# A change to a kernel

A Trainium2 kernel in raw Bass. Each change is traced through the code before it is run; then its result is given, and at the end why.

## The inputs

From the reference program:

~~~python
D_MODEL = 1024
BATCH = 1
SEQ = 512
DEPTH = 1
N_MEM = 256
CONV_CH = D_MODEL
CONV_WIDTH = 31
N_HEADS = 8
HEAD_DIM = D_MODEL // N_HEADS
ATTN_W = N_HEADS * HEAD_DIM
IDX_HEADS = 8
IDX_DIM = 64
TOPK_MAX = 256
Q_BLOCK = 128
X_HEADS = 4
X_HEAD_DIM = 128
X_W = X_HEADS * X_HEAD_DIM
D_FF = 4 * D_MODEL
EPS = 1e-6
IN_SIZES = (CONV_CH, CONV_CH, ATTN_W, ATTN_W, ATTN_W, IDX_HEADS * IDX_DIM, IDX_DIM, IDX_HEADS, D_MODEL, D_MODEL)
IN_WIDTH = sum(IN_SIZES)
ML_HEADS = 4
ML_QK = 64
ML_V = 128
ML_CONV = 4
ML_CHUNK = 64
MLA_HEADS = 8
MLA_NOPE = 64
MLA_ROPE = 32
MLA_V = 64
MLA_Q_RANK = 256
MLA_KV_RANK = 128
ROPE_THETA = 10000.0
D_FF_2 = 4 * D_MODEL
ML_WIDTH = ML_HEADS * ML_V
MLA_WIDTH = MLA_HEADS * MLA_V
MIX_WIDTH = ML_WIDTH + MLA_WIDTH
QK_COLS = 2 * ML_HEADS * ML_QK
GATE_COLS = 2 * ML_HEADS
IN_WIDTH_2 = QK_COLS + 2 * ML_WIDTH + GATE_COLS + MLA_Q_RANK + MLA_KV_RANK + MLA_ROPE
_drawn_inputs = setup_inputs
def setup_inputs(seed=0):
    out = dict(first_inputs(seed))
    for name, value in second_inputs(seed + 1).items():
        if name != "x":
            out[name + "_2"] = value
    return out
def setup_inputs(seed=0):
    import zlib
    import numpy as np
    out = dict(_drawn_inputs(seed))
    spreads = {}
    factors = {'norm_mix_g': 3.359,
     'b_gate': 8.0,
     'conv_ln_g': 5.128,
     'conv_ln_b': 5.342,
     'norm_x_g': 8.0,
     'norm_mem_g': 8.0,
     'conv_b_2': 15.195,
     'q_norm_2': 7.379,
     'kv_norm_2': 2.695,
     'norm_ffn_g': 4.187,
     'ml_head_norm_2': 7.511}
    for name, (base, spread) in spreads.items():
        noise = np.random.default_rng([zlib.crc32(name.encode()), seed]).standard_normal(out[name].shape)
        drawn = base * np.exp(spread * noise) if base else spread * noise
        out[name] = jnp.asarray(drawn.astype(out[name].dtype))
    for name, factor in factors.items():
        out[name] = (out[name] * factor).astype(out[name].dtype)
    return out
~~~

## The kernel

This version passes the check below. Parts that the changes do not touch are left out, as marked.

~~~python
from contextlib import ExitStack
import numpy as np
import concourse.bass as bass
from concourse import mybir
ALU = mybir.AluOpType
ACT = mybir.ActivationFunctionType
AX = mybir.AxisListType
F32 = mybir.dt.float32
F32R = mybir.dt.float32r
I32 = mybir.dt.int32
P = 128
D = 1024
KB = D // P
# ... lines 14 to 32 left out
MLA_V = 64
HALVES = 6
UPS = 4 * HALVES
BY_ORDER = ("L11", "S1", "S3", "S2", "L22", "L12", "S4")
SLOT = {name: n for n, name in enumerate(BY_ORDER)}
LEFT = ("L11", "L21", "L22", "L12")
SLOT["L21"] = SLOT["S1"]
M1, M5, M7, M6, M4, M2, M3 = range(7)
E1, O1, O2, T1, T3, T2, T4 = range(7)
PRODUCTS = 7
PARTS_DONE = 2 * PRODUCTS
WHOLE_STEPS = 7
def done_before(s, g):
    return (PARTS_DONE * HALVES + KB) * s + PARTS_DONE * g
def evac_before(s, g):
# ... lines 48 to 53 stand in the diff
    return (10 * HALVES + KB) * s + 10 * g
def b_at(s, j, n):
    g, p = j // 4, j // 2 % 2
    if evens_first(s, g):
        return b_before(s, g) + (2 * p + n if n <= 2 else 2 + 3 * p + n)
    return b_before(s, g) + 5 * p + n
def sum_at(s, j, n):
    g, p = j // 4, j // 2 % 2
    if evens_first(s, g):
        return 8 * (HALVES * s + g) + (p + n if n == 1 else 1 + 3 * p + n)
    return 8 * (HALVES * s + g) + 4 * p + n
RING = 4
AHEAD = 3
X_FILLED = (0, 2, 3, 5, 6, 7, 8, 9)
POOL_ADDS = (0, 2, 4)
# ... lines 69 to 71 left out
STAGES = [("V", 8), ("KI", 1), ("QI", 4), ("MK", 4), ("MV", 4), ("C", 16), ("G", 13), ("ATT", 16),
          ("GL", 3), ("AO", 8), ("CO", 8), ("MX", 8), ("QX", 4), ("OX", 4), ("FF1", 40), ("CQ", 2), ("CKV", 1),
          ("KR", 1), ("QK", 4), ("UQ", 2), ("UKV", 1), ("OA", 1), ("VM", 4), ("OM", 3), ("WO", 8), ("FF2", 40)]
CH = {}
_n = 0
for _name, _count in STAGES:
    CH[_name] = _n
    _n += _count
CHUNKS = _n
OUTS = [("V", 8), ("KI", 1), ("QI", 4), ("MK", 4), ("MV", 2), ("C", 16), ("G", 13), ("ATT", 16),
        ("GL", 3), ("AO", 8), ("CO", 8), ("MX", 8), ("QX", 4), ("OX", 8), ("FF1", 40), ("CQ", 2), ("CKV", 1),
        ("KR", 1), ("QK", 4), ("UQ", 8), ("UKV", 8), ("OA", 1), ("VM", 4), ("OM", 3), ("WO", 11), ("FF2", 44)]
# ... lines 84 to 88 left out
DVE_FROM = O["AO"]
# ... lines 90 to 126 left out
angles centred cn_hi_done cn_ready cn_scaled conv_done convact_ready cq_squared f_sq floors_done
# ... lines 128 to 136 left out
topk_step uq_out vm_rows wi_copied wi_turned x2_done x2_gained apart_hi apart_lo dn_sum dn_done dn_evac b_sum b_cast b_ready y_pool y_scaled y_written half_done half_rooted half_sums part_sq part_ssq qk_tanh post_tree post_sq first_w first_x
# ... lines 138 to 158 left out
def program(nc, stream, xT, memT, cols_in, consts_in, pos_in, out):
    with ExitStack() as ctx:
# ... lines 161 to 229 left out
        ff_t = at("ff_t", [P, 2, T], TMP0)
# ... lines 231 to 296 left out
        ps = [ctx.enter_context(nc.psum_tensor(f"bank{i}", [P, 512], F32)) for i in range(8)]
# ... lines 298 to 300 left out
        w_lo_done = sem("w_lo_done")
        chunk_done = sem("chunk_done")
        evac_act = sem("evac_act")
        evac_dve = sem("evac_dve")
# ... lines 305 to 311 left out
        sems = {n: sem(n) for n in SEMAPHORES.split()}
# ... lines 313 to 339 left out
        NAME = ("FF1", "FF2")
        def ff_chunk_at(s, j):
            return CH[NAME[s]] + j
        def ff_out_at(s, j):
            return O[NAME[s]] + j
        def up_bank(s, j):
            if s == 1 and j in (4, 5):
                return j + 2
            return ff_out_at(s, j) % RING
# ... lines 349 to 351 left out
        def _(sp):
# ... lines 353 to 366 left out
            def left(s, g, which):
                q = HALVES * s + g
                for name, last in zip(LEFT, (M1, M5, M4, M2)):
# ... lines 370 to 375 left out
                    else:
                        sp.wait_ge(chunk_done, CH["FF2"])
                    sp.dma_start(dn_raw[:, SLOT[name], :], stream[CHUNKS + 4 * q + LEFT.index(name)]
                                 ).then_inc(dn_landed[LEFT.index(name)], 16)
            with sp.Fori(1, CH["FF1"] // RING) as i:
# ... lines 381 to 385 left out
            for c in range(CH["FF1"] // RING * RING, CH["FF1"]):
                ring(c)
            left(0, 0, ("L11", "L21"))
            ring(CH["FF1"])
            left(0, 0, ("L22", "L12"))
            for c in range(CH["FF1"] + 1, CH["FF1"] + 4):
                ring(c)
            for g in range(HALVES):
                if g > 0:
                    left(0, g, LEFT)
                for j in range(4):
                    ring(CH["FF1"] + 4 * (g + 1) + j)
            for c in range(CH["FF1"] + UPS + 4, CH["FF2"] + 4):
                ring(c)
            left(1, 0, LEFT)
            for c in range(CH["FF2"] + 4, CH["FF2"] + 10):
                ring(c)
            left(1, 1, LEFT)
            for c in range(CH["FF2"] + 10, CH["FF2"] + 12):
                ring(c)
            for g in range(2, HALVES):
                left(1, g, LEFT)
                for j in range(4):
                    ring(CH["FF2"] + 4 * (g + 1) + j)
            for c in range(CH["FF2"] + UPS + 4, CHUNKS):
# ... lines 411 to 422 left out
        def _(pool):
            nc.gpsimd.memset(conv_in[:, :, 0:PAD], 0.0).then_inc(sems["pad_zeroed"], 1)
            def remainder(c, j):
                pool.wait_ge(w_hi_done, c + 1)
                nc.gpsimd.tensor_tensor(w_lo[:, j, :], w_raw[:, j, :], w_hi[:, j, :].bitcast(F32),
                                        ALU.subtract).then_inc(w_lo_done, 1)
            def late_rest(s, g):
                q = HALVES * s + g
                pool.wait_ge(sems["b_ready"], b_at(s, 4 * g + 2, 5))
                pool.wait_ge(sems["dn_sum"], 4 * q + 4)
                for name in ("S2", "L22", "L12", "S4"):
# ... lines 434 to 436 left out
                                            ).then_inc(sems["apart_lo"], 1)
            last = CH["FF2"] // RING
            mix = CH["WO"] // RING
            spare = slice(NOPE + ROPE, P)
            def first_remainder(half, done):
                t = slice(half * T, half * T + T)
                nc.gpsimd.tensor_tensor(w_lo[:, 0, t], w_raw[:, 0, t], w_hi[:, 0, t].bitcast(F32), ALU.subtract
                                        ).then_inc(done, 1)
            pool.wait_ge(sems["apart_hi"], 1)
            first_remainder(0, sems["apart_lo"])
            pool.wait_ge(w_hi_done, 1)
            first_remainder(1, w_lo_done)
            pool.wait_ge(w_lo_done, RING)
            with pool.Fori(1, CH["FF1"] // RING) as i:
                for j in range(RING):
# ... lines 452 to 461 stand in the diff
                remainder(c, c % RING)
            pool.wait_ge(sems["pv_done"], 4 * MLA_G)
            pool.wait_ge(w_lo_done, CH["CQ"] // RING * RING)
            nc.gpsimd.memset(qh[spare, :, :], 0.0).then_inc(sems["qk_rows_zeroed"], 1)
            pool.wait_ge(sems["qk_rows_zeroed"], 1)
            for c in range(CH["CQ"] // RING * RING, CH["OA"]):
                remainder(c, c % RING)
            pool.wait_ge(sems["cn_ready"], 3)
            pool.wait_ge(w_lo_done, CH["OA"])
            nc.gpsimd.memset(kh[spare, :, :], 0.0).then_inc(sems["qk_rows_zeroed"], 1)
            pool.wait_ge(sems["qk_rows_zeroed"], 2)
            for c in range(CH["OA"], CH["OM"]):
                remainder(c, c % RING)
            def second_residual(unit, steps):
# ... lines 476 to 494 left out
            for c in range(CH["OM"], CH["WO"] + 1):
                remainder(c, c % RING)
# ... lines 497 to 499 left out
            remainder(CH["WO"] + 1, 1)
# ... lines 501 to 503 left out
            remainder(CH["WO"] + 2, 2)
            ml_lo(2)
            remainder(CH["WO"] + 3, 3)
            ml_lo(3)
            with pool.Fori(mix + 1, last) as i:
                for j in range(RING):
                    remainder(RING * i + j, j)
            def post_add(h, j):
                t = slice(h * HT, h * HT + HT)
                pool.wait_ge(sems["post_scaled"], KB * h + j + 1)
                pool.wait_ge(sems["x2_done"], KB)
                nc.gpsimd.tensor_tensor(res[:, j, t], res[:, j, t], mixed[:, j, t], ALU.add
                                        ).then_inc(sems["post_added"], 1)
            remainder(CH["FF2"], 0)
            for j in range(1, KB):
                post_add(0, j)
            pool.wait_ge(w_lo_done, CH["FF2"] + 3)
# ... lines 521 to 529 stand in the diff
            for g in range(2, HALVES):
                for c in range(CH["FF2"] + 4 * g, CH["FF2"] + 4 * g + 4):
                    remainder(c, c % RING)
                late_rest(1, g)
            for c in range(CH["FF2"] + UPS, CHUNKS):
                remainder(c, c % RING)
            for h in range(2):
                t = slice(h * HT, h * HT + HT)
                for j in POOL_ADDS:
                    pool.wait_ge(sems["y_scaled"], h * KB + j + 1)
                    nc.gpsimd.tensor_tensor(y_out[:, j, t], ffy[:, j, t], res[:, j, t], ALU.add
                                            ).then_inc(sems["y_pool"], 1)
        @block.tensor
        def _(pe):
            def mm(o, l, r, start=True, stop=True):
# ... lines 545 to 549 left out
            def bank_free(o, first=None):
                if (o if first is None else first) >= DVE_FROM + RING:
                    pe.wait_ge(evac_dve, o - RING + 1 - DVE_FROM)
                elif first is not None or RING <= o <= DVE_FROM:
                    pe.wait_ge(evac_act, o - RING + 1)
            def chunk(c, slot, o, bank, hi, lo, width=T, ready=None, base=0, first=None, ks=range(KB)):
                if ks[0] == 0:
                    pe.wait_ge(w_lo_done, c + 1)
                    if o is not None:
                        bank_free(o, first)
                for k in ks:
                    if ready is not None:
# ... lines 562 to 577 left out
            def token_major(c0, o0, blocks, hi, lo, ready=None, base=0, beside=None, first=0):
                for t in range(first, RING):
                    slot = (c0 + t) % RING
                    for b in range(blocks):
                        if beside is not None:
                            beside(t, b)
                        if b == 0:
                            pe.wait_ge(w_lo_done, c0 + t + 1)
                        if t == 0:
                            bank_free(o0 + b)
                        for kk in range(2):
                            k = 2 * t + kk
                            if ready is not None and b == 0:
# ... lines 591 to 600 left out
            def stat(n, bank, parts, width=T):
                for k, (s, v, part) in enumerate(parts):
                    if s is not None:
# ... lines 604 to 606 left out
            def token_scales(squares, src, n, part=None, last=None):
                if part in (None, 0):
                    pe.wait_ge(*squares)
                    if last is not None:
                        pe.wait_ge(*last[0])
                    for tb in range(TB):
                        b = slice(tb * P, (tb + 1) * P)
                        m = mm(ps[STAT][:, tb:tb + 1], src[:, b], ones[:, 0:1], True, last is None)
                        if last is not None:
# ... lines 616 to 622 left out
            def attend(G0, n_heads, score, value, hook=None):
# ... lines 624 to 650 left out
                for n in range(n_units):
                    if n + 2 < n_units:
                        scores(n + 2)
                    if hook is not None:
# ... lines 655 to 666 left out
            def first_values():
# ... lines 668 to 673 left out
                for kk in range(2):
                    w = slice(kk * T, (kk + 1) * T)
                    pe.wait_ge(w_lo_done if kk else sems["apart_lo"], 1)
# ... lines 677 to 712 left out
            def mem_values(t, b):
                c, o = CH["MV"] + t, O["MV"] + b
                if b == 0:
                    pe.wait_ge(w_lo_done, c + 1)
# ... lines 717 to 769 left out
            pe.wait_ge(evac_act, DVE_FROM)
# ... lines 771 to 778 left out
            def xq_chunk(h, ks=range(KB)):
                if ks[0] == 0:
                    last = O["QX"] + (h - RING if h < XH - 1 else 0)
                    pe.wait_ge(evac_dve, last + 1 - DVE_FROM)
# ... lines 783 to 791 left out
            def x_score(G, qb, o):
                h = G - X_G
                pe.wait_ge(evac_dve, O["QX"] + h + 1 - DVE_FROM)
# ... lines 795 to 798 left out
            for j in range(XH):
                c = CH["OX"] + j
                pe.wait_ge(w_lo_done, c + 1)
# ... lines 802 to 813 left out
            def ff_up(s, j, ks=range(KB), ready=None, base=0):
                c, o = ff_chunk_at(s, j), ff_out_at(s, j)
                g = j // 4
                if g > 0 and ks[0] == 0 and up_bank(s, j) < RING:
                    pe.wait_ge(sems["dn_evac"], evac_before(s, min(g, HALVES) - 1) + 2 * (M4 + 1))
                chunk(c, c % RING, o if up_bank(s, j) < RING else None, up_bank(s, j), a_hi, a_lo, T, ready, base, ks=ks)
# ... lines 820 to 823 left out
                    o = ps[banks[h]][:, :]
                    for p in range(2):
                        t = slice(h * P, h * P + P)
                        xh, xl = f7_hi[:, p, x, t], f7_lo[:, p, x, t]
                        wh, wl = dn_top[n][:, p * T:p * T + T], dn_rest[:, n, p * T:p * T + T]
                        mm(o, xh, wh, p == 0, False)
                        mm(o, xh, wl, False, False)
                        m = mm(o, xl, wh, False, p == 1)
                    m.then_inc(sems["dn_done"], 1)
            def ff_down(s, g, norm=None):
                last, evac = 4 * g + 2, evac_before(s, g)
                if g > 0:
                    pe.wait_ge(sems["dn_evac"], evac_before(s, g - 1) + 2 * (M2 + 1))
                pe.wait_ge(sems["b_ready"], b_at(s, last, 1))
                product(s, g, M1, E1, (4, 5))
# ... lines 839 to 851 stand in the diff
                if norm is not None:
                    pe.wait_ge(sems["stat_root"], 9)
                product(s, g, M6, T2, (2, 3))
                pe.wait_ge(sems["dn_evac"], evac + 2 * (M7 + 1))
                product(s, g, M4, T4, (0, 1))
                pe.wait_ge(sems["dn_evac"], evac + 2 * (M1 + 1))
                pe.wait_ge(sems["b_ready"], b_at(s, last, 5))
                product(s, g, M2, O1, (4, 5))
                pe.wait_ge(sems["dn_evac"], evac + 2 * (M5 + 1))
                product(s, g, M3, O2, (6, 7))
            def turn_block(s, i):
                if i == 0:
                    pe.wait_ge(sems["dn_evac"], evac_before(s, HALVES) + WHOLE_STEPS)
                if i >= RING:
                    pe.wait_ge(sems["dn_evac"], added_at(s, i - RING))
# ... lines 867 to 870 left out
            def ff_last(s, downs):
# ... lines 872 to 876 left out
                for j in range(UPS + KB, UPS + KB + downs):
                    c, o = ff_chunk_at(s, j), ff_out_at(s, j)
# ... lines 879 to 910 left out
            for t in range(2):
                c = CH["UQ"] + t
                pe.wait_ge(w_lo_done, c + 1)
# ... lines 914 to 926 left out
            pe.wait_ge(w_lo_done, c + 1)
# ... lines 928 to 941 left out
            def turn_gates():
                pe.wait_ge(evac_dve, O["VM"] - DVE_FROM)
# ... lines 944 to 950 left out
            def values_step(tb, k):
                c, o = CH["VM"] + k // 2, O["VM"] + tb
                if tb == 0 and k % 2 == 0:
                    pe.wait_ge(w_lo_done, c + 1)
                if k == 0:
                    pe.wait_ge(evac_dve, o - DVE_FROM)
# ... lines 957 to 966 left out
            def gate_step(j, k):
                c, o = CH["OM"] + j, O["OM"] + j
                if k == 0:
                    pe.wait_ge(evac_dve, o - DVE_FROM)
# ... lines 971 to 978 left out
            def ml_step(h, st):
# ... lines 980 to 989 left out
                if 4 <= st < 4 + TB:
# ... lines 991 to 993 left out
                    if h == 0:
                        pe.wait_ge(evac_dve, O["VM"] + jb + 1 - DVE_FROM)
# ... lines 996 to 1053 left out
            pe.wait_ge(evac_dve, O["OA"] - DVE_FROM)
# ... lines 1055 to 1075 left out
            def wo_step(j, i):
                c, o, k = CH["WO"] + j, O["WO"] + j, order[i]
                if i == 0:
                    pe.wait_ge(w_lo_done, c + 1)
                    if j == 0:
                        pe.wait_ge(evac_dve, O["WO"] - DVE_FROM)
# ... lines 1082 to 1102 left out
            def wo_part(n, ks=range(KB)):
                j, a, b = WO_PARTS[n]
                c, o = CH["WO"] + j, O["WO"] + WO_WHOLE + n
                if ks[0] == 0:
                    if a == 0:
                        pe.wait_ge(w_lo_done, c + 1)
# ... lines 1109 to 1138 left out
            def up_half(j, h, k):
                c, o = CH["FF2"] + j, O["FF2"] + j
                t = slice(h * HT, h * HT + HT)
                if h == 0 and k == 0:
                    pe.wait_ge(w_lo_done, c + 1)
                    bank_free(o)
                pe.wait_ge(sems["hg_ready"], KB * (3 + h) + k + 1)
                m = three(ps[o % RING][:, t], w_slot(w_hi, c % RING, k), w_slot(w_lo, c % RING, k),
                          a_hi[:, k, t], a_lo[:, k, t], k == 0, k == KB - 1)
                if h == 1 and k == KB - 1:
                    m.then_inc(chunk_done, 1)
            for j in range(2):
                for k in range(3):
                    up_half(j, 0, k)
            for k in range(3, KB):
                up_half(0, 0, k)
                up_half(1, 0, k)
                if k == 3:
                    wo_sums(1)
            for k in range(KB):
# ... lines 1159 to 1166 stand in the diff
                mm(ps[2][:, :], ones, mixed[:, 0, :]).then_inc(sems["post_summed"], 1)
            ff_up(1, 3)
            ff_up(1, 4)
            ff_up(1, 5)
            ff_down(1, 0, norm_pre_mlp)
            ff_up(1, 6)
            ff_up(1, 7)
            ff_down(1, 1)
            for g in range(2, HALVES):
                for j in range(4 * g, 4 * g + 4):
                    ff_up(1, j)
                ff_down(1, g)
            ff_last(1, WHOLE)
            def end_part(n, ks=range(KB)):
                j, a, b = PARTS[n]
                c, o = CHUNKS - KB + j, O["FF2"] + UPS + KB + n
                if ks[0] == 0:
                    if a == 0:
                        pe.wait_ge(w_lo_done, c + 1)
# ... lines 1186 to 1220 left out
        def _(act):
# ... lines 1222 to 1228 left out
            def round_to(c):
                while rounded[0] <= min(c + AHEAD, CHUNKS - 1):
                    n = rounded[0]
                    round_chunk(n, n % RING, n // RING + 1)
                    rounded[0] += 1
            def root(n, dst, bank, scale, width=T, sums=None):
                if sums is None:
# ... lines 1236 to 1239 left out
            def empty(c, o, dst, rows=slice(0, P), width=T, row_block=None):
                if row_block is None:
# ... lines 1242 to 1245 left out
            def attend(G0, n_heads, hook=None, after=None):
# ... lines 1247 to 1268 left out
                for n in range(n_units):
                    if hook is not None:
# ... lines 1271 to 1276 left out
                    if after is not None:
# ... lines 1278 to 1343 left out
            for n in range(3 * IDX_HEADS):
# ... lines 1345 to 1348 left out
                A.activation(relu[:, n % 2, 0:(qb + 1) * P], ps[6 + n % 2][:, 0:(qb + 1) * P], ACT.Relu,
# ... lines 1350 to 1396 left out
            act.wait_ge(evac_act, DVE_FROM)
# ... lines 1398 to 1427 left out
            def residual(e, hset, i, gain, dst_hi, done, src=None, gain_g=None):
                src = res if src is None else src
                act.wait_ge(*done)
                if dst_hi is not None:
# ... lines 1432 to 1435 left out
                if gain_g is not None:
# ... lines 1437 to 1439 left out
            for j in range(KB):
                round_to(CH["MX"] + j)
                residual(0, 0, j, col("norm_x_g", j), b_hi, (evac_dve, O["MX"] + j + 1 - DVE_FROM))
# ... lines 1443 to 1449 left out
            for j in range(KB):
                round_to(CH["OX"] + j // 2)
                residual(1, 1, j, col("norm_ffn_g", j), a_hi, (evac_dve, O["OX"] + j + 1 - DVE_FROM))
            round_to(CH["FF1"])
            def top(s, g, *names):
                q = HALVES * s + g
                for name in names:
                    n = SLOT[name]
                    if name in LEFT:
                        act.wait_ge(dn_landed[LEFT.index(name)], LANDED_X + 16 * (q + 1))
                    else:
                        act.wait_ge(sems["dn_sum"], 4 * q + {"S3": 1, "S1": 2, "S2": 3, "S4": 4}[name])
                    if g > 0:
                        act.wait_ge(sems["dn_done"], done_before(s, g - 1) + 2 * (n + 1))
                    else:
# ... lines 1465 to 1470 stand in the diff
                A.activation(ff_f[:, j % 4, :], ff_t[:, j % 2, :], ACT.Square).then_inc(sems["f_sq"], 1)
            def even_casts(s, j):
                f, p = 32 * s + j, j // 2 % 2
                act.wait_ge(sems["f_sq"], f + 1)
                if j >= 4:
                    act.wait_ge(sems["dn_done"], done_before(s, j // 4))
                A.copy(f7_hi[:, p, E1, :], ff_f[:, j % 4, 0:HT]).then_inc(sems["b_cast"], 1)
                act.wait_ge(sems["b_sum"], sum_at(s, j, 1))
                A.copy(f7_hi[:, p, T1, :], t1_of(p)).then_inc(sems["b_cast"], 1)
            def odd_casts(s, j):
                f, p = 32 * s + j, j // 2 % 2
                act.wait_ge(sems["b_sum"], sum_at(s, j, 2))
                A.copy(f7_hi[:, p, T3, :], comb[:, 1, :]).then_inc(sems["b_cast"], 1)
                act.wait_ge(sems["b_sum"], sum_at(s, j, 4))
                A.copy(f7_hi[:, p, T2:T4 + 1, :], comb[:, 2:4, :]).then_inc(sems["b_cast"], 1)
                act.wait_ge(sems["f_sq"], f + 1)
                A.copy(f7_hi[:, p, O1:O2 + 1, :], ff_f[:, j % 4, :].rearrange("p (h t) -> p h t", h=2)
                       ).then_inc(sems["b_cast"], 1)
            def ff_half(s, g):
                j = 4 * g
                square_up(s, j)
                even_casts(s, j)
                top(s, g, "S2", "L22")
                square_up(s, j + 1)
                odd_casts(s, j + 1)
                top(s, g, "L12", "S4")
                square_up(s, j + 2)
                even_casts(s, j + 2)
                square_up(s, j + 3)
                odd_casts(s, j + 3)
                round_to(ff_chunk_at(s, j + 7) - AHEAD)
            def ff_last(s, last, beside=None, downs=KB):
                for j in range(UPS, UPS + KB + downs):
                    if beside is not None:
                        beside(j - UPS)
                    round_to(ff_chunk_at(s, j))
                    o, i = ff_out_at(s, j), j - UPS
                    if i < KB:
                        f = 32 * s + j
                        act.wait_ge(evac_dve, o + 1 - DVE_FROM)
                        if i >= 2:
                            act.wait_ge(sems["b_ready"], b_before(s, HALVES) + i - 1)
                        A.activation(ff_f[:, i % 2, :], ff_t[:, i % 2, :], ACT.Square).then_inc(sems["f_sq"], 1)
                        act.wait_ge(sems["f_sq"], f + 1)
                        A.copy(b_hi[:, i, :], ff_f[:, i % 2, :]).then_inc(sems["b_cast"], 1)
                    else:
                        last(i - KB, o)
            rr = slice(NOPE, NOPE + ROPE)
            def rotary(j):
                if j == 0:
                    act.wait_ge(sems["dn_done"], done_before(0, HALVES))
                    act.wait_ge(sems["gains_ready"], 2)
                    act.dma_start(posi[:, :], pos_in.to_broadcast([P, T])).then_inc(sems["late_landed"], 16)
                if j == KB + 5:
# ... lines 1525 to 1535 stand in the diff
            odd_casts(0, 1)
            square_up(0, 3)
            top(0, 0, "L22")
            odd_casts(0, 3)
            top(0, 0, "L12", "S4")
            round_to(CH["FF1"] + 7 - AHEAD)
            for g in range(1, HALVES):
                top(0, g, "L11", "S1", "S3")
                ff_half(0, g)
            ff_last(0, lambda i, o: residual(
                2, 2, i, g2g[:, i:i + 1], a_hi, (evac_dve, o + 1 - DVE_FROM), gain_g=col("norm_final_g", i)),
                rotary)
            round_to(CH["CQ"])
            root(4, rstd[:, :], STAT, 1.0 / D)
# ... lines 1550 to 1553 left out
            for i in range(3):
                act.wait_ge(evac_dve, O["CQ"] + i + 1 - DVE_FROM)
                A.activation(cq_sq[:, i, :], cq[:, i, :], ACT.Square).then_inc(sems["cq_squared"], 1)
                round_to(CH["CQ"] + 1 + i)
            act.wait_ge(evac_dve, O["KR"] + 1 - DVE_FROM)
# ... lines 1559 to 1580 left out
            def open_gate(j):
                act.wait_ge(evac_dve, (O["OA"] if j == 0 else O["OM"] + j - 1) + 1 - DVE_FROM)
# ... lines 1583 to 1692 left out
            for j in range(WO_WHOLE):
                round_to(CH["WO"] + j)
                residual(3, None, j, None, None, (evac_dve, O["WO"] + j + 1 - DVE_FROM), src=mixed)
            def wo_square(n):
                j, a, b = WO_PARTS[n]
                act.wait_ge(evac_dve, O["WO"] + WO_WHOLE + n + 1 - DVE_FROM)
# ... lines 1699 to 1722 left out
            round_to(CH["FF2"] - AHEAD)
# ... lines 1724 to 1728 left out
            round_to(CH["FF2"] + 1 - AHEAD)
# ... lines 1730 to 1736 left out
            round_to(CH["FF2"] + 2 - AHEAD)
            post_row(0, 6)
            half_root(1, 2, STAT)
            post_row(0, 7)
            for j in range(LATE_SQUARES, KB):
                post_square(0, j)
            round_to(CH["FF2"])
            for j in range(KB):
                post_row(1, j)
            top(1, 0, "L11")
            square_up(1, 0)
            square_up(1, 1)
            even_casts(1, 0)
            top(1, 0, "S1")
            round_to(CH["FF2"] + 1)
            square_up(1, 2)
# ... lines 1753 to 1767 stand in the diff
            square_up(1, 6)
            top(1, 1, "S3")
            even_casts(1, 6)
            odd_casts(1, 5)
            top(1, 1, "S2")
            square_up(1, 7)
            odd_casts(1, 7)
            top(1, 1, "L22", "L12", "S4")
            round_to(CH["FF2"] + 11 - AHEAD)
            for g in range(2, HALVES):
                top(1, g, "L11", "S1", "S3")
                ff_half(1, g)
            def end_square(n):
                j, a, b = PARTS[n]
                act.wait_ge(evac_dve, O["FF2"] + UPS + KB + n + 1 - DVE_FROM)
# ... lines 1783 to 1794 left out
        def _(dve):
# ... lines 1796 to 1814 left out
            def attend(G0, n_heads, hook=None):
# ... lines 1816 to 1836 left out
                for n in range(n_units):
# ... lines 1838 to 1842 left out
                    if hook is not None:
# ... lines 1844 to 1859 left out
            def weights_lo(c):
                j = c % RING
                dve.wait_ge(w_hi_done, c + 1)
                dve.wait_ge(w_lo_done, c)
                V.tensor_tensor(w_lo[:, j, :], w_raw[:, j, :], w_hi[:, j, :].bitcast(F32), ALU.subtract
                                ).then_inc(w_lo_done, 1)
            for k in range(KB):
                if k >= 2 and k % 2 == 0:
                    weights_lo(k // 2)
# ... lines 1869 to 1979 left out
            def tap(j, k, acc, start=None, out=None):
                u, w = conv_in[:, j, k:k + T], col("conv_w", j * TAPS + k)
                out = acc if out is None else out
# ... lines 1983 to 1985 left out
                else:
                    dve.wait_ge(sems["tap_done"], latest[j])
                    m = V.scalar_tensor_tensor(out=out, in0=u, scalar=w, in1=acc if start is None else start,
# ... lines 1989 to 2013 left out
            def ln_add(k, src):
                dve.wait_ge(sems["ln_added"], k - 1 + (KB - 1) * (src is ln_sq))
# ... lines 2016 to 2070 left out
            for j in range(KB):
# ... lines 2072 to 2074 left out
                dve.wait_ge(evac_dve, O["CO"] + j + 1 - DVE_FROM)
# ... lines 2076 to 2094 left out
            def accumulate(o, t, i, own=True):
                if own:
                    dve.wait_ge(evac_dve, o - DVE_FROM)
# ... lines 2098 to 2121 left out
            def left_sum(s, g, name):
                q = HALVES * s + g
                base = done_before(s, g - 1)
                def slot(name):
                    return dn_raw[:, SLOT[name], :]
                def landed(name):
                    dve.wait_ge(dn_landed[LEFT.index(name)], LANDED_X + 16 * (q + 1))
                if name == "S3":
                    landed("L11")
                    landed("L21")
                    if g > 0:
                        dve.wait_ge(sems["dn_done"], base + 2 * (M7 + 1))
                    ins = V.tensor_tensor(slot("S3"), slot("L11"), slot("L21"), ALU.subtract)
                elif name == "S1":
                    landed("L22")
                    dve.wait_ge(sems["dn_sum"], 4 * q + 1)
                    ins = V.tensor_tensor(slot("S1"), slot("L21"), slot("L22"), ALU.add)
                elif name == "S2":
                    if g > 0:
                        dve.wait_ge(sems["dn_done"], base + 2 * (M6 + 1))
                    dve.wait_ge(sems["dn_sum"], 4 * q + 2)
                    ins = V.tensor_tensor(slot("S2"), slot("S1"), slot("L11"), ALU.subtract)
                else:
                    landed("L12")
                    if g > 0:
                        dve.wait_ge(sems["dn_done"], base + 2 * (M3 + 1))
                    dve.wait_ge(sems["dn_sum"], 4 * q + 3)
                    ins = V.tensor_tensor(slot("S4"), slot("L12"), slot("S2"), ALU.subtract)
                ins.then_inc(sems["dn_sum"], 1)
            def early_rest(s, g, name):
                q, n = HALVES * s + g, SLOT[name]
                dve.wait_ge(sems["apart_hi"], APART + PRODUCTS * q + n + 1)
                dve.wait_ge(sems["apart_lo"], APART + PRODUCTS * q + n)
                dve.wait_ge(sems["dn_sum"], 4 * q + 3)
                V.tensor_tensor(dn_rest[:, n, :], dn_raw[:, n, :], dn_top[n].bitcast(F32), ALU.subtract
# ... lines 2157 to 2163 stand in the diff
            def even_block(s, j):
                f, p = 32 * s + j, j // 2 % 2
                block_f = ff_f[:, j % 4, :]
                dve.wait_ge(sems["f_sq"], f + 1)
                if j >= 4:
                    dve.wait_ge(sems["b_ready"], b_at(s, j - 4, 5))
                V.tensor_tensor(t1_of(p), block_f[:, HT:T], block_f[:, 0:HT], ALU.subtract
                                ).then_inc(sems["b_sum"], 1)
            def even_lo(s, j):
                p = j // 2 % 2
                dve.wait_ge(sems["b_cast"], b_at(s, j, 1))
                V.tensor_tensor(f7_lo[:, p, E1, :], ff_f[:, j % 4, 0:HT], f7_hi[:, p, E1, :].bitcast(F32), ALU.subtract
                                ).then_inc(sems["b_ready"], 1)
                dve.wait_ge(sems["b_cast"], b_at(s, j, 2))
                V.tensor_tensor(f7_lo[:, p, T1, :], t1_of(p), f7_hi[:, p, T1, :].bitcast(F32), ALU.subtract
                                ).then_inc(sems["b_ready"], 1)
            def odd_block(s, j):
                f, p = 32 * s + j, j // 2 % 2
                even_f, odd_f = ff_f[:, (j - 1) % 4, :], ff_f[:, j % 4, :]
                dve.wait_ge(sems["f_sq"], f + 1)
# ... lines 2184 to 2221 left out
            def ff_half(s, g):
                j = 4 * g
                left_sum(s, g, "S4")
                evict_up(s, j)
                early_rest(s, g, "L11")
                even_block(s, j)
                even_lo(s, j)
                early_rest(s, g, "S1")
                evict_up(s, j + 1)
                odd_block(s, j + 1)
                early_rest(s, g, "S3")
                evict_up(s, j + 2)
                even_block(s, j + 2)
                even_lo(s, j + 2)
                evict_up(s, j + 3)
                odd_block(s, j + 3)
                take_products(s, g)
            def ff_whole(s):
                top, end = slice(0, 2), slice(2, 4)
# ... lines 2241 to 2244 left out
                whole(0, ytok[:, top, low], a1[:, :, :])
# ... lines 2246 to 2248 left out
                whole(5, ytok[:, top, high], u2[:, :, :])
# ... lines 2250 to 2264 left out
            def ff_last(s, dst, last, beside=None, downs=KB):
                for j in range(UPS, UPS + KB + downs):
                    o, i = ff_out_at(s, j), j - UPS
                    if beside is not None:
                        beside(i)
                    dve.wait_ge(chunk_done, ff_chunk_at(s, j) + 1)
                    bank = ps[o % RING][:, :]
                    if i < KB:
                        f = 32 * s + j
                        dve.wait_ge(sems["f_sq"], f - 1)
                        V.scalar_tensor_tensor(out=ff_t[:, i % 2, :], in0=bank, scalar=0.0, in1=rstd[:, :],
# ... lines 2276 to 2283 left out
                    else:
                        if i == KB:
                            dve.wait_ge(sems["dn_evac"], added_at(s, KB - 1))
                        dve.wait_ge(evac_dve, o - DVE_FROM)
# ... lines 2288 to 2310 left out
                    dst, turn_off, off = ((sinT, 0.0, 0.0), (cosT, 0.25, float(np.pi / 2)))[j - KB - 1]
                    n = 2 + 6 * (j - KB - 1)
                    stepwise(V.tensor_scalar(kq, ang, 1.0 / TWO_PI, turn_off, ALU.mult, ALU.add), n + 1)
                    stepwise(V.tensor_scalar(kq, kq, ROUND, ROUND, ALU.add, ALU.subtract), n + 2)
                    src = ang
                    for i, part in enumerate((PI_HI, PI_MID, PI_LO)):
                        stepwise(V.scalar_tensor_tensor(out=dst, in0=kq, scalar=-part, in1=src, op0=ALU.mult,
                                                        op1=ALU.add), n + 3 + i)
                        src = dst
                    stepwise(V.tensor_scalar(dst, dst, off, PI_SAFE, ALU.add, ALU.min), n + 6)
                    V.tensor_scalar(dst, dst, -PI_SAFE, None, ALU.max).then_inc(sems["angles"], 1)
                if j == 2 * KB - 1:
                    dve.wait_ge(sems["sines"], 2)
                    V.tensor_scalar(sinT, sinT, con("misc", 1, SIGN_COL), None, ALU.mult
                                    ).then_inc(sems["rope_step"], 1)
# ... lines 2326 to 2345 stand in the diff
            for g in range(1, HALVES):
                left_sum(0, g, "S3")
                left_sum(0, g, "S1")
                left_sum(0, g, "S2")
                ff_half(0, g)
            ff_whole(0)
            ff_last(0, res, last_ff1, rotary)
            rt = ssq
            inverse(4, rstd[:, :])
            V.tensor_tensor(sq[:, 0, :], rstd[:, :], rstd[:, :], ALU.mult).then_inc(sems["rt_step"], 1)
            dve.wait_ge(sems["rt_step"], 1)
            dve.wait_ge(sems["stat_ready"], 6)
            V.scalar_tensor_tensor(out=sq[:, 0, :], in0=ps[5][:, :], scalar=1.0 / D, in1=sq[:, 0, :],
                                   op0=ALU.mult, op1=ALU.mult).then_inc(sems["rt_step"], 1)
            inverse(5, sq[:, 0, :])
# ... lines 2361 to 2377 left out
            def qk_tap(pair, k):
                for e, j in enumerate((pair, pair + 2)):
                    if k == 0:
                        dve.wait_ge(evac_dve, O["QK"] + j + 1 - DVE_FROM)
# ... lines 2382 to 2421 left out
            for t in range(2):
# ... lines 2423 to 2428 left out
                dve.wait_ge(evac_dve, o + 2 - DVE_FROM)
# ... lines 2430 to 2654 left out
            weights_lo(CH["FF2"] + 1)
# ... lines 2656 to 2661 left out
            post_split(0, 3)
            wo_add(4)
            post_scale(0, 6)
            post_split(0, 4)
            post_scale(0, 7)
            post_split(0, 5)
            weights_lo(CH["FF2"] + 2)
            post_split(0, 6)
            post_split(0, 7)
            half_spread(1, 2)
            post_scale(1, 0)
            post_scale(1, 1)
            for j in range(2, KB):
                post_scale(1, j)
                post_split(1, j - 2)
# ... lines 2677 to 2708 stand in the diff
            left_sum(1, 1, "S2")
            even_block(1, 4)
# ... lines 2711 to 2723 stand in the diff
                left_sum(1, g, "S3")
                left_sum(1, g, "S1")
                left_sum(1, g, "S2")
                ff_half(1, g)
                if g == 2:
                    dve.wait_ge(sems["stat_root"], 9)
                    V.reciprocal(rstd[:, :], rstd[:, :]).then_inc(sems["rstd_ready"], 1)
                    dve.wait_ge(sems["rstd_ready"], 11)
            ff_whole(1)
            def add_part(n):
                _, a, b = PARTS[n]
                if n in LAST_PART:
                    return
                dve.wait_ge(sems["part_sq"], len(WO_PARTS) + n + 1)
                if n == 0:
# ... lines 2739 to 2743 left out
            def end_out(n):
                j, a, b = PARTS[n]
                o = O["FF2"] + UPS + KB + n
# ... lines 2747 to 2750 left out
                dve.wait_ge(evac_dve, o - DVE_FROM)
# ... lines 2752 to 2923 left out
~~~

## The check

Each version is built for the chip and then run in the instruction-level simulator with its race detector on. The run must end, and the outputs must be finite and agree with the reference within bounds. A version can fail by a data race, a semaphore race, a deadlock, NaN or inf, wrong values, a read of memory that it has not written, or a refusal by the build. The simulator fills memory that was never written with NaN and refuses most reads of bytes that still belong to an earlier tile.

## Change 1, to the kernel above

~~~diff
--- before.py
+++ after.py
@@ -48,6 +48,8 @@
     return (PARTS_DONE * HALVES + WHOLE_STEPS + 1 + 2 * KB) * s + PARTS_DONE * g
 def added_at(s, i):
     return evac_before(s, HALVES) + WHOLE_STEPS + 1 + (2 - s) * (i + 1)
+def act_max(s, j):
+    return j < 4 * (s + 1)
 def evens_first(s, g):
     return g == 0 or s == 1 and g == 1
 def b_before(s, g):
@@ -452,10 +454,10 @@
                     remainder(RING * i + j, j)
             for c in range(CH["FF1"] // RING * RING, CH["FF1"] + 3):
                 remainder(c, c % RING)
-            pool.wait_ge(sems["dn_sum"], 4)
-            remainder(CH["FF1"] + 3, (CH["FF1"] + 3) % RING)
             for g in range(HALVES):
                 late_rest(0, g)
+                if g == 0:
+                    pool.wait_ge(w_lo_done, CH["FF1"] + 4)
                 for c in range(CH["FF1"] + 4 * (g + 1), CH["FF1"] + 4 * (g + 2)):
                     remainder(c, c % RING)
             for c in range(CH["FF1"] + UPS + 4, CH["CQ"] // RING * RING):
@@ -521,9 +523,8 @@
             remainder(CH["FF2"] + 3, 3)
             for j in range(1, KB):
                 post_add(1, j)
-            remainder(CH["FF2"] + 4, 0)
-            remainder(CH["FF2"] + 5, 1)
             late_rest(1, 0)
+            pool.wait_ge(w_lo_done, CH["FF2"] + 6)
             remainder(CH["FF2"] + 6, 2)
             remainder(CH["FF2"] + 7, 3)
             late_rest(1, 1)
@@ -839,13 +840,12 @@
                 if g > 0:
                     pe.wait_ge(sems["dn_evac"], evac)
                 elif s == 1:
+                    norm()
                     pe.wait_ge(evac_dve, ff_out_at(1, 6) - DVE_FROM)
                 else:
                     pe.wait_ge(sems["stat_root"], 4)
                 pe.wait_ge(sems["b_ready"], b_at(s, last, 2))
                 product(s, g, M5, T1, (6, 7))
-                if norm is not None:
-                    norm()
                 pe.wait_ge(sems["b_ready"], b_at(s, last, 3))
                 product(s, g, M7, T3, (0, 1))
                 pe.wait_ge(sems["b_ready"], b_at(s, last, 4))
@@ -1159,8 +1159,11 @@
                 if k == 1:
                     wo_scales(1)
                 up_half(2, 0, k)
-            for k in range(KB):
+            for k in range(5):
                 for j in range(3):
+                    up_half(j, 1, k)
+            for j in range(3):
+                for k in range(5, KB):
                     up_half(j, 1, k)
             def norm_pre_mlp():
                 pe.wait_ge(sems["post_tree"], 6)
@@ -1465,6 +1468,12 @@
                         act.wait_ge(chunk_done, CH[NAME[s]])
                     A.copy(dn_top[n], dn_raw[:, n, :]).then_inc(sems["apart_hi"], 1)
             def square_up(s, j):
+                if act_max(s, j):
+                    act.wait_ge(chunk_done, ff_chunk_at(s, j) + 1)
+                    if 32 * s + j >= 2:
+                        act.wait_ge(sems["f_sq"], 32 * s + j - 1)
+                    act.wait_ge(evac_dve, ff_out_at(s, j) - DVE_FROM)
+                    A.activation(ff_t[:, j % 2, :], ps[up_bank(s, j)][:, :], ACT.Relu).then_inc(evac_dve, 1)
                 act.wait_ge(evac_dve, ff_out_at(s, j) + 1 - DVE_FROM)
                 if j >= 4:
                     act.wait_ge(sems["b_ready"], b_at(s, j - 4, 5))
@@ -1525,11 +1534,13 @@
                     act.wait_ge(sems["angles"], 2)
                     A.activation(ropet[:, 1, :], ropet[:, 1, :], ACT.Sin).then_inc(sems["sines"], 1)
                     A.activation(ropet[:, 0, :], ropet[:, 0, :], ACT.Sin).then_inc(sems["sines"], 1)
-            top(0, 0, "L11", "S1", "S3")
+            top(0, 0, "L11")
             square_up(0, 0)
             even_casts(0, 0)
+            top(0, 0, "S1")
+            square_up(0, 1)
+            top(0, 0, "S3")
             root(3, rstd[:, :], 6, 1.0 / D)
-            square_up(0, 1)
             square_up(0, 2)
             even_casts(0, 2)
             top(0, 0, "S2")
@@ -1753,15 +1764,15 @@
             even_casts(1, 2)
             round_to(CH["FF2"] + 2)
             top(1, 0, "S3")
+            square_up(1, 3)
             odd_casts(1, 1)
             top(1, 0, "S2")
-            square_up(1, 3)
+            square_up(1, 4)
+            round_to(CH["FF2"] + 4)
+            square_up(1, 5)
             odd_casts(1, 3)
             root(9, rstd[:, :], 2, 1.0 / D, sums=(sems["post_summed"], 1))
             top(1, 0, "L22", "L12", "S4")
-            square_up(1, 4)
-            square_up(1, 5)
-            round_to(CH["FF2"] + 4)
             top(1, 1, "L11")
             even_casts(1, 4)
             top(1, 1, "S1")
@@ -2157,7 +2168,10 @@
                                 ).then_inc(sems["apart_lo"], 1)
             def evict_up(s, j):
                 f = 32 * s + j
+                if act_max(s, j):
+                    return
                 dve.wait_ge(chunk_done, ff_chunk_at(s, j) + 1)
+                dve.wait_ge(evac_dve, ff_out_at(s, j) - DVE_FROM)
                 if f >= 2:
                     dve.wait_ge(sems["f_sq"], f - 1)
                 V.tensor_scalar(ff_t[:, j % 2, :], ps[up_bank(s, j)][:, :], 0.0, None, ALU.max).then_inc(evac_dve, 1)
@@ -2326,20 +2340,17 @@
             dve.wait_ge(sems["gains_ready"], 2)
             left_sum(0, 0, "S3")
             left_sum(0, 0, "S1")
+            even_block(0, 0)
             left_sum(0, 0, "S2")
-            left_sum(0, 0, "S4")
-            evict_up(0, 0)
-            even_block(0, 0)
             even_lo(0, 0)
             early_rest(0, 0, "L11")
-            evict_up(0, 1)
-            evict_up(0, 2)
+            weights_lo(CH["FF1"] + 3)
+            early_rest(0, 0, "S1")
             even_block(0, 2)
             even_lo(0, 2)
-            early_rest(0, 0, "S1")
             odd_block(0, 1)
+            left_sum(0, 0, "S4")
             early_rest(0, 0, "S3")
-            evict_up(0, 3)
             odd_block(0, 3)
             take_products(0, 0)
             inverse(3, rstd[:, :])
@@ -2677,32 +2688,28 @@
             post_split(1, KB - 2)
             post_split(1, KB - 1)
             left_sum(1, 0, "S3")
-            evict_up(1, 0)
-            evict_up(1, 1)
             left_sum(1, 0, "S1")
             even_block(1, 0)
             even_lo(1, 0)
-            evict_up(1, 2)
-            left_sum(1, 0, "S2")
+            weights_lo(CH["FF2"] + 4)
+            early_rest(1, 0, "L11")
             even_block(1, 2)
             even_lo(1, 2)
-            early_rest(1, 0, "L11")
+            left_sum(1, 0, "S2")
             early_rest(1, 0, "S1")
+            weights_lo(CH["FF2"] + 5)
             odd_block(1, 1)
             early_rest(1, 0, "S3")
-            evict_up(1, 3)
             post_tree(0)
             post_tree(1)
+            left_sum(1, 0, "S4")
             odd_block(1, 3)
-            left_sum(1, 0, "S4")
-            evict_up(1, 4)
-            evict_up(1, 5)
             take(1, 0, M1, a1_part, (4, 5))
             take(1, 0, M5, a5_part, (6, 7))
             take(1, 0, M7, y22, (0, 1))
+            left_sum(1, 1, "S3")
             take(1, 0, M6, u2_part, (2, 3))
             take(1, 0, M4, y21, (0, 1))
-            left_sum(1, 1, "S3")
             take(1, 0, M2, y11, (4, 5))
             left_sum(1, 1, "S1")
             take(1, 0, M3, y12, (6, 7))
@@ -2711,13 +2718,11 @@
             even_lo(1, 4)
             early_rest(1, 1, "L11")
             early_rest(1, 1, "S1")
-            evict_up(1, 6)
             early_rest(1, 1, "S3")
             even_block(1, 6)
             even_lo(1, 6)
             odd_block(1, 5)
             left_sum(1, 1, "S4")
-            evict_up(1, 7)
             odd_block(1, 7)
             take_products(1, 1)
             for g in range(2, HALVES):
~~~

### Trace

1. Hunks in the diff's order.
- `act_max(s, j)`: true for j < 4 at s=0 and j < 8 at s=1.
- Pool, FF1: `remainder(CH["FF1"] + 3, ...)` and its `dn_sum` wait go; a `w_lo_done` wait comes after `late_rest(0, 0)`.
- Pool, FF2: remainders FF2+4 and FF2+5 go; `w_lo_done >= CH["FF2"] + 6` comes after `late_rest(1, 0)`.
- PE `ff_down`: `norm()` moves before M5.
- PE: the second-half `up_half` loop is regrouped over j and k.
- ACT `square_up`: a Relu from PSUM `up_bank` into `ff_t`, incrementing `evac_dve`.
- ACT g=0 lists at s=0 and s=1: `top`, `square_up`, `odd_casts`, `round_to` reordered.
- DVE `evict_up`: early return, and an added `evac_dve` wait.
- DVE s=0, g=0: `left_sum`, `even_block`, `early_rest` reordered, `weights_lo(CH["FF1"] + 3)` added.
- DVE s=1, g=0 and g=1: the same kind of reordering, `weights_lo` for FF2+4 and FF2+5 added.

2. `evac_dve` now has two engines incrementing it. Can one wait be met by either? ACT waits `evac_dve >= ff_out_at(s, j) - DVE_FROM` before its Relu, and DVE now waits the same in `evict_up`. At s=0 outputs 0 to 3 are ACT's, each behind the previous count; DVE's j=4 waits for the fourth. At s=1 ACT holds 0 to 7 and DVE's j=8 waits for eight. The counts form one chain, so this closes.

3. Is `ff_t[:, j % 2, :]` overwritten while still read? Its reader is the Square of j-2, and the Relu waits `f_sq >= 32*s + j - 1`. For s=0, j=2 that is 1, Square 0 finished. For s=1, j=0 it is 31, the Square of the seventh late block of s=0 (24+8=32 in all). This closes. What else lies at TMP0 is in left-out lines. Relu with a PSUM input and an SBUF output is legal on ScalarE; the Trainium skill's PSUM page lets it read PSUM.

4. Weights at FF1. The STAGES sums give CH["FF1"]=101, so Pool's loop covers chunks 100 to 103 and DVE's `weights_lo(104)` takes the next, in slot 0. It waits `w_hi_done >= 105` and `w_lo_done >= 104`. ACT's `round_to(CH["FF1"])` reaches min(101+3), which is chunk 104, before the `top` list. Pool waits `w_lo_done >= 105` before chunk 105. The counting sequence stays single file.

5. Does the s=0, g=0 order stall? DVE: S3 (`dn_sum` 1), S1 (2), `even_block(0, 0)` on `f_sq >= 1`, S2 (3), `even_lo`, then `early_rest(0, 0, "L11")`. ACT: `top` L11 needs only the landing, `square_up(0, 0)` feeds `f_sq`, `even_casts` needs `b_sum` 1 from `even_block`. `early_rest` waits `dn_sum >= 4*q + 3` = 3, already reached by S2. Later `early_rest` S1 and S3 need `apart_hi` for slots 1 and 2, which ACT copies after `dn_sum` 2 and 1. S4 comes before `odd_block(0, 3)`, and `late_rest(0, 0)` needs `dn_sum` 4. No cycle appears here.

6. Does the s=1, g=0 order keep the same property? Here q = HALVES*1 + 0 = 6. Each of the six s=0 halves gives S3, S1, S2, S4, so `dn_sum` stands at 24 at the end of s=0. The new DVE sequence:
- `left_sum(1, 0, "S3")`: `dn_sum` 25.
- `left_sum(1, 0, "S1")`: waits 25, gives 26.
- `even_block(1, 0)`, `even_lo(1, 0)`, `weights_lo(CH["FF2"] + 4)`: no `dn_sum` increment.
- `early_rest(1, 0, "L11")`: `dve.wait_ge(sems["dn_sum"], 4 * q + 3)`, which is 27.
- `even_block(1, 2)`, `even_lo(1, 2)`, and only then `left_sum(1, 0, "S2")`, which would make 27.

7. Could something else raise `dn_sum` to 27? The only printed increment is `ins.then_inc(sems["dn_sum"], 1)` at the end of `left_sum`, called on DVE; ACT's `top` and Pool's `late_rest` only wait on it. The diff leaves the wait in `early_rest` as it was. In the earlier version `left_sum(1, 0, "S2")` stood two even-block calls before `early_rest(1, 0, "L11")`; the move reverses them. The Trainium skill's overview describes one instruction stream and one program counter per engine, so a wait in DVE's stream holds everything after it, the missing increment included. DVE waits for its own later instruction.

8. The other engines follow. ACT gets through `top(1, 0, "S3")` (needs 25) but stops on DVE's `odd_block(1, 1)` or, for `top(1, 0, "S2")`, on `dn_sum` 27. Pool's `late_rest(1, 0)` needs `dn_sum` 28. PE's `ff_down(1, 0)` never sees its later `b_ready` counts. None can break the stall.

9. The remaining hunks. The regrouped `up_half` visits the same (j, k) set: k 0 to 4 for j 0 to 2, then each j with k 5 to 7, so `chunk_done` is still raised at k=7 in the order j=0, 1, 2. Moving `norm()` earlier puts its wait on `post_tree` 6 ahead of M5, and DVE's `post_tree` calls precede `odd_block(1, 3)`; on their own these show no new stall, though their inner lines are left out.

10. Weighing. The `evac_dve` sharing, the `ff_t` reuse and the moved weight remainders are ordered by their printed waits. The self-wait on `dn_sum` 27 is met on every schedule, with no dependence on timing, and nothing printed fails earlier. The forecast is that the run, or the build if it looks for the cycle, ends in a deadlock at the start of the second feed-forward.

Verdict before the run: it deadlocks (chance of passing: 3 in 100).

### Result

The version deadlocked.

~~~text
DeadlockException: Deadlock detected!
simulate(): machine quiescent with 46 timeline(s) still parked — deadlock:
  core 0 I-10960: parked on SemWait { wait: SyncWait { sync_type: semaphore, id: 240, ant_name: Some("b_sum"), wait_mode: sem_ge_imm, wait_value: Some(50), wait_reg: None }, receive_overhead_ns: 8 }
  core 0 I-15484: parked on SemWait { wait: SyncWait { sync_type: semaphore, id: 237, ant_name: Some("dn_sum"), wait_mode: sem_ge_imm, wait_value: Some(27), wait_reg: None }, receive_overhead_ns: 7 }
  core 0 I-453: parked on SemWait { wait: SyncWait { sync_type: semaphore, id: 106, ant_name: Some("chunk_done"), wait_mode: sem_ge_imm, wait_value: Some(174), wait_reg: None }, receive_overhead_ns: 0 }
  core 0 I-7053: parked on SemWait { wait: SyncWait { sync_type: semaphore, id: 105, ant_name: Some("w_lo_done"), wait_mode: sem_ge_imm, wait_value: Some(174), wait_reg: None }, receive_overhead_ns: 29 }
[cut]
~~~

## Trying a fix

Steps 6 and 7 found this fault: I-15484, parked on `dn_sum` 27, matches `early_rest(1, 0, "L11")`. The `b_sum` 50 wait needs `even_block(1, 2)`, further down DVE's stream. A repair must put `left_sum(1, 0, "S2")` ahead of that wait, leaving the wait itself intact.

~~~diff
--- before.py
+++ after.py
@@ -2693,8 +2693,8 @@
             even_lo(1, 0)
             weights_lo(CH["FF2"] + 4)
+            left_sum(1, 0, "S2")
             early_rest(1, 0, "L11")
             even_block(1, 2)
             even_lo(1, 2)
-            left_sum(1, 0, "S2")
             early_rest(1, 0, "S1")
             weights_lo(CH["FF2"] + 5)
~~~

`left_sum(1, 0, "S2")` waits only for `dn_sum` 26, which S1 has supplied, and raises 27 before `early_rest` asks for it. `even_block(1, 2)` then gives `b_sum` 50. ACT rounds chunks FF2+4 and FF2+5 before DVE needs them, and the S4 sum precedes `odd_block(1, 3)`. The remaining risk is a race at TMP0 or in the shared counters, hidden in left-out lines; the printed waits form a complete order. Chance of passing: 83 in 100.

The patched version passed the check.

The pass confirms that the stall is gone and that nothing the check detects was behind it; the patched version was not run on a chip. The patch cures the fault and keeps every moved Relu and weight remainder, giving up only the place of `even_block(1, 2)` and `even_lo(1, 2)` ahead of the S2 sum. "the printed waits form a complete order" claims more than the print shows: the bodies of `round_chunk` and `post_tree`, among others, are left out. No hunk was tested alone.

## Why change 1 failed

The deciding rule comes from the code: `early_rest` waits for `4 * q + 3`, the count that the third `left_sum` of its half supplies on the same VectorE stream. Before the change `left_sum(1, 0, "S2")` stood ahead of `early_rest(1, 0, "L11")`.

A chip would hang as well: the architecture page gives each engine one program counter, and the debugging page lists unsatisfiable semaphore waits as a hang cause.

The trace in hindsight. The forecast of a deadlock was right, and steps 6 and 7 decided it.

Step 8 is false in "ACT gets through `top(1, 0, "S3")` (needs 25) but stops on DVE's `odd_block(1, 1)` or, for `top(1, 0, "S2")`, on `dn_sum` 27". `even_casts(1, 2)` comes earlier and needs `even_block(1, 2)`, which is behind the stalled wait. ScalarE stops there, at `sum_at(1, 2, 1)` = 8*6 + 1 + 1. The same step also places TensorE too late: `ff_up(1, 5)` stands before `ff_down(1, 0)` and waits for `w_lo_done` 174, which `weights_lo(CH["FF2"] + 5)` would supply from behind the stalled wait, so TensorE does not reach `ff_down(1, 0)`.

Step 5 is false in "`top` L11 needs only the landing": at g = 0 the `else` branch of `top` also has `act.wait_ge(chunk_done, CH[NAME[s]])`, a count of the chunks before this feed-forward, so the conclusion of that step stands.

The patched version settles the doubts of step 9 about `norm()` and the `up_half` regrouping, and that of step 3 about TMP0, as far as the simulator goes. The lines that lay out TMP0 remain left out.

To carry over. When calls are reordered within one engine's stream, recount each semaphore that this stream both raises and waits on, and check that every wait's count is reached by increments that stand before it, or by increments on another engine that do not themselves depend on a later instruction of this stream.
